# A change to a kernel

A Trainium2 kernel in Tile. Each change is traced through the code before it is run; then its result is given, and at the end why.

## The inputs

From the reference program:

~~~python
D_MODEL = 2048
BATCH = 1
SEQ = 256
DEPTH = 1
N_DIFF_HEADS = 8
DIFF_QK_DIM = 64
DIFF_V_DIM = 2 * DIFF_QK_DIM
N_DSA_HEADS = 8
DSA_HEAD_DIM = 128
N_IDX_HEADS = 16
IDX_DIM = 64
INDEX_TOPK = 256
D_FF = ((8 * D_MODEL // 3 + 255) // 256) * 256
ROPE_THETA = 500000.0
ROPE_FRACTION = 4
Q_BLOCK = 128
ADA_CHUNKS = 6
RMS_EPS = 1e-6
DIFF_Q = N_DIFF_HEADS * 2 * DIFF_QK_DIM
DIFF_K = N_DIFF_HEADS * 2 * DIFF_QK_DIM
DIFF_V = N_DIFF_HEADS * DIFF_V_DIM
DSA_Q = N_DSA_HEADS * DSA_HEAD_DIM
DSA_K = DSA_HEAD_DIM
DSA_V = DSA_HEAD_DIM
IDX_Q = N_IDX_HEADS * IDX_DIM
IDX_K = IDX_DIM
IDX_W = N_IDX_HEADS
PROJ_SIZES = (DIFF_Q, DIFF_K, DIFF_V, DSA_Q, DSA_K, DSA_V, IDX_Q, IDX_K, IDX_W)
PROJ_TOTAL = sum(PROJ_SIZES)
MIX_WIDTH = DIFF_V + N_DSA_HEADS * DSA_HEAD_DIM
kernel_name = "hybrid_diffattn_dsa_swiglu_adaln"
_drawn_inputs = setup_inputs
def setup_inputs(seed: int = 0) -> dict:
    key = jax.random.key(seed)
    ks = jax.random.split(key, 20)
    f32 = jnp.float32
    def nrm(k, shape, scale):
        return jax.random.normal(k, shape, f32) * scale
    def gain(k, shape):
        return 1.0 + 0.05 * jax.random.normal(k, shape, f32)
    x = jax.random.normal(ks[0], (BATCH, SEQ, D_MODEL), f32)
    c = jax.random.normal(ks[1], (BATCH, D_MODEL), f32)
    offset = jax.random.randint(ks[2], (BATCH, 1), 0, 1024, dtype=jnp.int32)
    positions = (jnp.arange(SEQ, dtype=jnp.int32)[None, :] + offset).astype(jnp.int32)
    return {
        "x": x,
        "c": c,
        "positions": positions,
        "w_ada": nrm(ks[3], (DEPTH, D_MODEL, ADA_CHUNKS * D_MODEL), 0.5 * D_MODEL ** -0.5),
        "b_ada": nrm(ks[4], (DEPTH, ADA_CHUNKS * D_MODEL), 0.02),
        "g_attn_pre": gain(ks[5], (DEPTH, D_MODEL)),
        "g_attn_post": gain(ks[6], (DEPTH, D_MODEL)),
        "g_ffn_pre": gain(ks[7], (DEPTH, D_MODEL)),
        "g_ffn_post": gain(ks[8], (DEPTH, D_MODEL)),
        "w_in": nrm(ks[9], (DEPTH, D_MODEL, PROJ_TOTAL), D_MODEL ** -0.5),
        "lambda_q1": nrm(ks[10], (DEPTH, DIFF_QK_DIM), 0.1),
        "lambda_k1": nrm(ks[11], (DEPTH, DIFF_QK_DIM), 0.1),
        "lambda_q2": nrm(ks[12], (DEPTH, DIFF_QK_DIM), 0.1),
        "lambda_k2": nrm(ks[13], (DEPTH, DIFF_QK_DIM), 0.1),
        "g_diff_sub": gain(ks[14], (DEPTH, DIFF_V_DIM)),
        "w_o": nrm(ks[15], (DEPTH, MIX_WIDTH, D_MODEL), MIX_WIDTH ** -0.5),
        "w_gate": nrm(ks[16], (DEPTH, D_MODEL, D_FF), D_MODEL ** -0.5),
        "w_up": nrm(ks[17], (DEPTH, D_MODEL, D_FF), D_MODEL ** -0.5),
        "w_down": nrm(ks[18], (DEPTH, D_FF, D_MODEL), D_FF ** -0.5),
    }
def setup_inputs(seed=0):
    import zlib
    import numpy as np
    out = dict(_drawn_inputs(seed))
    spreads = {}
    factors = {'g_attn_post': 3.584,
     'g_ffn_pre': 2.887,
     'g_ffn_post': 3.92,
     'lambda_q1': 8.0,
     'lambda_q2': 2.864,
     'g_diff_sub': 4.143}
    for name, (base, spread) in spreads.items():
        noise = np.random.default_rng([zlib.crc32(name.encode()), seed]).standard_normal(out[name].shape)
        drawn = base * np.exp(spread * noise) if base else spread * noise
        out[name] = __import__('jax').numpy.asarray(drawn.astype(out[name].dtype))
    for name, factor in factors.items():
        out[name] = (out[name] * factor).astype(out[name].dtype)
    return out
~~~

## The kernel

This version passes the check below. Parts that the changes do not touch are left out, as marked.

~~~python
import math
from contextlib import ExitStack
import numpy as np
import concourse.bacc as _bacc
import concourse.bass as bass
import concourse.tile as tile
from concourse import mybir
from concourse.bass_utils import run_bass_kernel_spmd as _run
from concourse.masks import make_identity
from concourse._compat import with_exitstack
F32 = mybir.dt.float32
F32R = mybir.dt.float32r
I32 = mybir.dt.int32
BF16 = mybir.dt.bfloat16
AF = mybir.ActivationFunctionType
ALU = mybir.AluOpType
AX = mybir.AxisListType
PSUM = bass.MemoryType.PSUM
P = 128
S = 256
T = 2
D = 2048
KT = D // P
NPROJ = 5456
DFF = 5632
EPS = 1e-6
NEG = -(2.0 ** 100)
TOPK = min(256, S // 4)
C_DQ, C_DK, C_DV, C_SQ, C_SK, C_SV, C_IQ, C_IK, C_IW = (
    0, 1024, 2048, 3072, 4096, 4224, 4352, 5376, 5440)
LAM_INIT = 0.8 - 0.6 * math.exp(-0.3 * 0)
IDX_SCALE = (16 ** -0.5) * (64 ** -0.5)
INV_FREQ = [float(np.float32(500000.0 ** (-(2 * i) / 32.0))) for i in range(16)]
TWO_PI = 2.0 * math.pi
GROUPS = (1, 1, 2, 4, 8)
A_DVE = ()
RATE = (1, 1, 1, 2)
ATT = 1
FRATE = 1
RAW = 5
WB = 3
AHEAD = 2
GF_EVERY = 2
NSPLIT = 4
# ... lines 45 to 48 left out
def layer(ctx, tc, x, c, positions, w_ada, b_ada, g_attn_pre, g_attn_post, g_ffn_pre,
# ... lines 50 to 52 left out
    PE, DVE, ACT, POOL, SP = nc.tensor, nc.vector, nc.scalar, nc.gpsimd, nc.sync
    uid = [0]
    def nm(s):
        uid[0] += 1
        return f"{s}{uid[0]}"
    const = ctx.enter_context(tc.tile_pool(name="const", bufs=1))
    wp = ctx.enter_context(tc.tile_pool(name="wp", bufs=1))
    big = ctx.enter_context(tc.tile_pool(name="big", bufs=1))
    mmp = ctx.enter_context(tc.tile_pool(name="mmp", bufs=4, space=PSUM))
    trp = ctx.enter_context(tc.tile_pool(name="trp", bufs=3, space=PSUM))
    adp = ctx.enter_context(tc.tile_pool(name="adp", bufs=1, space=PSUM))
    def mm_bank():
        return mmp.tile([P, 512], F32, tag="mm", name=nm("mm"))
    def tr_bank():
        return trp.tile([P, 512], F32, tag="tr", name=nm("tr"))
    def ct(shape, name, dt=F32):
        return const.tile(shape, dt, tag=name, name=name)
# ... lines 70 to 77 left out
    M = ct([P, 384], "mask", BF16)
    POOL.memset(M, 0.0)
    for c0 in (0, 256):
        POOL.affine_select(out=M[:, c0:c0 + P], in_=M[:, c0:c0 + P], pattern=[[-1, P]],
                           compare_op=ALU.is_ge, fill=NEG, base=0, channel_multiplier=1)
    warm = ct([P, 1], "warm")
    ACT.activation(warm, nhalf[:, 0:1], AF.Silu)
    sel = ct([P, 2], "sel")
# ... lines 86 to 88 left out
    R1 = wp.tile([64, P], F32, tag="hf", name="rows1", bufs=2)
# ... lines 90 to 92 left out
    xx = big.tile([P, 2, 4096], F32, tag="bigB", name="xx")
# ... lines 94 to 98 left out
    R2 = wp.tile([49, P], F32, tag="hf", name="rows2", bufs=2)
    pos_i = ct([P, T], "pos_i", I32)
    def late_rows():
        SP.dma_start(R2[0:16], g_ffn_pre[0].rearrange("(r p) -> r p", p=P))
        SP.dma_start(R2[16:48], b_rows[48:80])
        SP.dma_start(R2[48:49], g_diff_sub[0:1])
        SP.dma_start(pos_i, positions[0].rearrange("(t p) -> p t", p=P))
    def to_cols(rows, n, name):
        tr = tr_bank()
        PE.transpose(tr[:, :n], rows, ident[:n, :n])
        o = ct([P, n], name)
        DVE.tensor_copy(o, tr[:, :n])
        return o
# ... lines 112 to 115 left out
    def rstd(o, ss, n, width, eng=DVE):
        t_ = const.tile([P, n], F32, tag=f"rs{n}", name=nm("rs"), bufs=2)
        eng.tensor_scalar(t_, ss, 1.0 / width, EPS, op0=ALU.mult, op1=ALU.add)
        POOL.tensor_tensor(o, t_, nhalf[:, :n], op=ALU.pow)
    def wload(rows, k0, nk, c0, n, more=None):
        raw = wp.tile([P, 2048], F32, tag="raw", name=nm("raw"), bufs=RAW)
        rv = raw[:, :nk * n].rearrange("p (k n) -> p k n", n=n)
        SP.dma_start(rv, rows[k0 * P:(k0 + nk) * P, c0:c0 + n].rearrange("(k p) n -> p k n", p=P))
        parts = {}
        for a in range(0, nk, 2):
            m = min(2, nk - a)
            step = min(n, 1024 // m)
            for b in range(0, n, step):
                w = min(step, n - b)
                if more is not None and a + m == nk:
                    both = more.tile([P, 2, 1024], F32R, tag="part", name=nm("xhl"))
                    hi, lo = both[:, 0], both[:, 1]
                else:
                    hi = wp.tile([P, 1024], F32R, tag="whi", name=nm("whi"), bufs=WB)
                    lo = wp.tile([P, 1024], F32R, tag="wlo", name=nm("wlo"), bufs=WB)
                hv = hi[:, :m * w].rearrange("p (k n) -> p k n", n=w)
                lv = lo[:, :m * w].rearrange("p (k n) -> p k n", n=w)
                src = rv[:, a:a + m, b:b + w]
                ACT.activation(hv, src, AF.Copy)
                DVE.tensor_tensor(lv, src, hv.bitcast(F32), op=ALU.subtract)
                for i in range(m):
                    for q in range(0, w, 512):
                        e = min(q + 512, w)
                        parts[k0 + a + i, (b + q) // 512] = (hv[:, i, q:e], lv[:, i, q:e])
        return parts
    def mm3(ps, L, lk, t, whi, wlo, start, stop, pin=False):
        hi, lo = L[:, 0, lk, t * P:(t + 1) * P], L[:, 1, lk, t * P:(t + 1) * P]
        i = PE.matmul(ps, lhsT=hi, rhs=whi, start=start, stop=False)
        if pin:
            tc.keep_in_program_order(i)
        PE.matmul(ps, lhsT=hi, rhs=wlo, start=False, stop=False)
        PE.matmul(ps, lhsT=lo, rhs=whi, start=False, stop=stop)
    ada_w = w_ada[0]
    modA = ct([P, 2, KT], "modA")
    modF = ct([P, 2, KT], "modF")
    units, loaded, used, after = [], [0], [0], []
    def ada_block(col0s, n, on_pe, finish, brow=None):
        st = {}
        kk = 2048 // n
        nu = KT // kk
        nb = len(col0s)
        def new_acc(b):
            st["acc", b] = wp.tile([P, 1024], F32, tag="aacc", name=nm("aacc"), bufs=2)
        def load(b, u):
            if u == 0 and brow is not None and (b == 0 or not on_pe):
                new_acc(b)
                if not on_pe:
                    POOL.memset(st["acc", b][:, :n], 0.0)
                SP.dma_start(st["acc", b][0:1, :n], brow)
            raw = wp.tile([P, 2048], F32, tag="raw", name=nm("raw"), bufs=RAW)
            st[b, u] = raw.rearrange("p (k n) -> p k n", n=n)
            SP.dma_start(st[b, u], ada_w[u * kk * P:(u + 1) * kk * P, col0s[b]:col0s[b] + n]
                         .rearrange("(k p) n -> p k n", p=P))
        def use(b, u):
            if u == 0 and b == 0 and on_pe:
                st["ps"] = adp.tile([P, 512], F32, tag="ad", name=nm("ad"))
            if u == 0 and brow is None and not on_pe:
                new_acc(b)
            for i in range(kk):
                k = u * kk + i
                w = st[b, u][:, i, :]
                if on_pe:
                    j = k % 4
                    extra = brow is not None and j == 0
                    PE.matmul(st["ps"][32 * j:32 * j + 32, :n], lhsT=c33[:, k, 1 - b:33 - b], rhs=w,
                              start=(b == 0 and k < 4), stop=(b == nb - 1 and k >= 12 and not extra),
                              tile_position=(0, 32 * j))
                    continue
                acc = st["acc", b][:, :n]
                if k == 0 and brow is None:
                    DVE.tensor_scalar(acc, w, csil[:, 0:1], None, op0=ALU.mult)
                else:
                    DVE.scalar_tensor_tensor(acc, w, csil[:, k:k + 1], acc, op0=ALU.mult, op1=ALU.add)
            if u == nu - 1 and b == nb - 1:
                if on_pe:
                    if brow is None:
                        new_acc(0)
                    acc = st["acc", 0]
                    if brow is not None:
                        PE.matmul(st["ps"][0:32, :n], lhsT=ident[0:1, 0:32], rhs=acc[0:1, :n],
                                  start=False, stop=True, tile_position=(0, 0))
                    ACT.activation(acc[:, :n], st["ps"][:, :n], AF.Copy)
                    after.append(lambda: finish([acc]))
                else:
                    after.append(lambda: finish([st["acc", b] for b in range(nb)]))
        for b in range(nb):
            for u in range(nu):
                units.append((lambda b=b, u=u: load(b, u), lambda b=b, u=u: use(b, u)))
    def ada_loads():
        while loaded[0] < min(len(units), used[0] + AHEAD):
            units[loaded[0]][0]()
            loaded[0] += 1
    def ada_finish():
        while after:
            after.pop(0)()
    def ada_step(n=1):
        for _ in range(n):
            ada_finish()
            ada_loads()
            if used[0] < len(units):
                units[used[0]][1]()
                used[0] += 1
        ada_loads()
    def ada_until(n):
        if used[0] < n:
            ada_step(n - used[0])
        ada_finish()
    def ada_cols(dst, chunk, bcol, g, col, n, on_pe):
        m, k0 = n // P, col // P
        def finish(accs):
            ps = tr_bank()
            for i in range(m):
                if len(accs) == 1:
                    PE.matmul(ps[:, 2 * i:2 * i + 2], lhsT=accs[0][:, i * P:(i + 1) * P], rhs=sel,
                              start=True, stop=True)
                else:
                    for b in range(2):
                        PE.matmul(ps[:, 2 * i + b:2 * i + b + 1], lhsT=accs[b][:, i * P:(i + 1) * P],
                                  rhs=ones[:, 0:1], start=True, stop=True)
            d = dst[:, :, k0:k0 + m]
            DVE.tensor_tensor(d, ps[:, :2 * m].rearrange("p (m b) -> p b m", b=2),
                              bcol.rearrange("p (b k) -> p b k", b=2)[:, :, k0:k0 + m], op=ALU.add)
            DVE.scalar_tensor_tensor(d[:, 1], d[:, 1], 1.0, g[:, k0:k0 + m], op0=ALU.add, op1=ALU.mult)
        ada_block([chunk * D + col, (chunk + 1) * D + col], n, on_pe, finish)
    def ada_gate(G, chunk, col, n):
        c0 = chunk * D + col
        def finish(accs):
            for a in range(0, n, 512):
                ps = tr_bank()
                PE.matmul(ps, lhsT=ones, rhs=accs[0][:, a:a + 512], start=True, stop=True)
                g = G[:, col + a:col + a + 512]
                DVE.tensor_tensor(g, ps, g, op=ALU.mult)
        ada_block([c0], n, False, finish, b_ada[0:1, c0:c0 + n])
    ph1 = ExitStack()
    pp = ph1.enter_context(tc.tile_pool(name="pp", bufs=1))
    c33 = pp.tile([P, 528], F32, tag="nsel", name="c33").rearrange("p (k n) -> p k n", n=33)
    POOL.memset(c33, 0.0)
    DVE.tensor_copy(c33[:, :, 1], csil)
    ssx = ct([P, T], "ssx")
    rx = ct([P, T], "rx")
    for t in range(T):
        ACT.activation(xx[:, 1, 2048 * t:2048 * t + 2048], xs[:, t], AF.Square, accum_out=ssx[:, t:t + 1])
    rstd(rx, ssx, T, D)
    for t in range(T):
        DVE.tensor_scalar(xs[:, t], xs[:, t], rx[:, t:t + 1], None, op0=ALU.mult)
    for k0 in range(0, KT, 4):
        for t in range(T):
            tr = tr_bank()
# ... lines 269 to 272 left out
    def make_h(H, src, mod, k, qs=slice(0, S), lk=None, on_act=True):
        lk = k if lk is None else lk
        n = qs.stop - qs.start
        hf = wp.tile([P, S], F32, tag="hf", name=nm("hf"), bufs=2)
        hi, lo = H[:, 0, lk, qs], H[:, 1, lk, qs]
        if on_act:
            ACT.activation(hf[:, :n], src, AF.Identity, bias=mod[:, 0, k:k + 1], scale=mod[:, 1, k:k + 1])
            ACT.activation(hi, hf[:, :n], AF.Copy)
        else:
            ACT.activation(hi, src, AF.Identity, bias=mod[:, 0, k:k + 1], scale=mod[:, 1, k:k + 1])
            DVE.tensor_scalar(hf[:, :n], src, mod[:, 1, k:k + 1], mod[:, 0, k:k + 1],
                              op0=ALU.mult, op1=ALU.add)
        DVE.tensor_tensor(lo, hf[:, :n], hi.bitcast(F32), op=ALU.subtract)
    PR = pp.tile([P, T, NPROJ], F32, tag="PR", name="PR")
    Hs = {}
    def group_h(gi, k0, nk):
        H = pp.tile([P, 2, max(GROUPS[gi % 2::2]), S], F32R, tag=f"h{gi % 2}", name=nm("h"))
        for k in range(nk):
            make_h(H, xT[:, k0 + k, :], modA, k0 + k, lk=k)
        Hs[gi] = H
    lam_t = ct([P, 2], "lam_t")
    nlam = ct([P, 1], "nlam")
    def rope(t, c0, heads, d):
        rot = d // 4
        f = rot // 2
        n = heads * rot
        xv = PR[:, t, c0:c0 + heads * d].rearrange("p (h d) -> p h d", d=d)[:, :, :rot] \
            .rearrange("p h (s f) -> p h s f", s=2)
        cst, snt = (cs8, sn8) if f == 8 else (cs, sn)
        m = pp.tile([P, 2, P], F32, tag="on", name=nm("rp"), bufs=2)
        m1, m2 = m[:, 0], m[:, 1]
        v1 = m1[:, :n].rearrange("p (h s f) -> p h s f", s=2, f=f)
        v2 = m2[:, :n].rearrange("p (h s f) -> p h s f", s=2, f=f)
        DVE.tensor_tensor(v1, xv, cst[:, t, None, None, :].to_broadcast([P, heads, 2, f]), op=ALU.mult)
        for s in range(2):
            DVE.tensor_tensor(v2[:, :, s, :], xv[:, :, 1 - s, :],
                               snt[:, t, s, None, :].to_broadcast([P, heads, f]), op=ALU.mult)
        DVE.tensor_tensor(xv, v1, v2, op=ALU.add)
    score = pp.tile([P, 384], F32, tag="score", name="score")
    nselb = pp.tile([P, 384], BF16, tag="nselb", name="nselb")
    iwS = pp.tile([P, T, 16], F32, tag="iwS", name="iwS")
    ikT = pp.tile([P, S], F32, tag="ikT", name="ikT")
    skT = pp.tile([P, S], F32, tag="skT", name="skT")
    SEG = (slice(0, 128), slice(128, 384))
    acc_started = [False]
    def idx_keys():
        ik2 = pp.tile([P, T, 2, 64], F32, tag="on", name="ik2", bufs=2)
        tr = tr_bank()
        for t in range(T):
            src = PR[:, t, C_IK:C_IK + 64]
            DVE.tensor_copy(ik2[:, t], src[:, None, :].to_broadcast([P, 2, 64]))
            DVE.tensor_scalar(iwS[:, t], PR[:, t, C_IW:C_IW + 16], IDX_SCALE, None, op0=ALU.mult)
            PE.transpose(tr[:, t * P:(t + 1) * P], ik2[:, t].rearrange("p a b -> p (a b)"), ident)
        DVE.tensor_copy(ikT, tr[:, :S])
    def to_T(dst_cols, copy_eng=None):
        tr = tr_bank()
        for i, (t, c0) in enumerate(dst_cols):
            PE.transpose(tr[:, i * P:(i + 1) * P], PR[:, t, c0:c0 + P], ident)
        n = len(dst_cols) * P
        o = pp.tile([P, 512], F32, tag="qT", name=nm("qT"), bufs=2)
        ACT.activation(o[:, :n], tr[:, :n], AF.Copy)
        return o
    def idx_pairs(p0):
        st = {}
        def s0():
            st["q"] = to_T([(0, C_IQ + p0 * P), (1, C_IQ + p0 * P),
                            (0, C_IQ + (p0 + 1) * P), (1, C_IQ + (p0 + 1) * P)])
        def pair(j):
            sc = [tr_bank() for _ in range(2)]
            for t in range(T):
                for i in range(2):
                    r = slice(64 * i, 64 * i + 64)
                    PE.matmul(sc[i][:, SEG[t]], lhsT=st["q"][r, (2 * j + t) * P:(2 * j + t + 1) * P],
                              rhs=ikT[r, :P * (t + 1)], start=True, stop=True)
            for i in range(2):
                rl = pp.tile([P, 384], F32, tag="pT", name=nm("rl"), bufs=2)
                ACT.activation(rl, sc[i][:, :384], AF.Relu)
                h = 2 * (p0 + j) + i
                for t in range(T):
                    w = iwS[:, t, h:h + 1]
                    if not acc_started[0]:
                        DVE.tensor_scalar(score[:, SEG[t]], rl[:, SEG[t]], w, None, op0=ALU.mult)
                    else:
                        DVE.scalar_tensor_tensor(score[:, SEG[t]], rl[:, SEG[t]], w,
                                                 score[:, SEG[t]], op0=ALU.mult, op1=ALU.add)
                acc_started[0] = True
        return [s0, lambda: pair(0), lambda: pair(1)]
    jobs, newjobs, active = [], [], []
    def attn_step(admit=1):
        for _ in range(admit):
            if jobs:
                active.append(jobs.pop(0))
        for j in list(active):
            j.pop(0)()
            if not j:
                active.remove(j)
    def top_k():
        m8 = pp.tile([P, T, 8], F32, tag="m8", name="m8")
        nsel = pp.tile([P, 528], F32, tag="nsel", name="nsel")[:, :384]
        def head():
            tr = tr_bank()
            for t in range(T):
                PE.transpose(tr[:, t * P:(t + 1) * P], PR[:, t, C_SK:C_SK + P], ident)
            DVE.tensor_copy(skT, tr[:, :S])
            DVE.tensor_tensor(score, score, M, op=ALU.add)
        def rounds(r0):
            for r in range(r0, r0 + 2):
                for t in range(T):
                    src = (score if r == 0 else nsel)[:, SEG[t]]
                    DVE.max(m8[:, t], src)
                    DVE.match_replace(nsel[:, SEG[t]], m8[:, t], src, NEG)
        def tail():
            DVE.tensor_tensor(nsel, nsel, score, op=ALU.is_equal)
            DVE.tensor_scalar(nselb, nsel, NEG, None, op0=ALU.mult)
        return [head] + [lambda r=r: rounds(r) for r in range(0, TOPK // 8, 2)] + [tail]
    mixT = [None]
    mixed = set()
    def score_banks(mask, mms):
        sc = [tr_bank() for _ in range(2)]
        for i in range(2):
            PE.matmul(sc[i][:, :384], lhsT=identb, rhs=mask, start=True, stop=False)
        for t in range(T):
            for i in range(2):
                l, r = mms(i, t)
                PE.matmul(sc[i][:, SEG[t]], lhsT=l, rhs=r, start=False, stop=(t == T - 1))
        return sc
    def softmax_parts(sc, scale):
        s = pp.tile([P, 2, 384], F32, tag="sc", name=nm("s"), bufs=2)
        mx = pp.tile([P, 2, T], F32, tag="mx", name=nm("mx"), bufs=2)
        l = pp.tile([P, 2, T], F32, tag="l", name=nm("l"), bufs=2)
        for i in range(2):
            for t in range(T):
                DVE.tensor_reduce(mx[:, i, t:t + 1], sc[i][:, SEG[t]], axis=AX.X, op=ALU.max)
            DVE.tensor_scalar(mx[:, i], mx[:, i], -scale, None, op0=ALU.mult)
            for t in range(T):
                ACT.activation(s[:, i, SEG[t]], sc[i][:, SEG[t]], AF.Exp, bias=mx[:, i, t:t + 1],
                               scale=scale, accum_out=l[:, i, t:t + 1])
        return s, l
    def p_T(s2d):
        tr = tr_bank()
        for i in range(3):
            PE.transpose(tr[:, i * P:(i + 1) * P], s2d[:, i * P:(i + 1) * P], ident)
        o = pp.tile([P, 384], F32, tag="pT", name=nm("pT"), bufs=2)
        ACT.activation(o, tr[:, :384], AF.Copy)
        return o
    def dsa_pair(j):
        mt = mixT[0]
        c0 = C_SQ + 2 * j * P
        st = {}
        def s0():
            st["q"] = to_T([(0, c0), (1, c0), (0, c0 + P), (1, c0 + P)])
        def s1():
            qT = st["q"]
            sc = score_banks(nselb, lambda i, t: (qT[:, (2 * i + t) * P:(2 * i + t + 1) * P],
                                                  skT[:, :P * (t + 1)]))
            st["s"], st["l"] = softmax_parts(sc, 128 ** -0.5)
        def s2():
            s, l = st["s"], st["l"]
            DVE.reciprocal(l, l)
            for i in range(2):
                for t in range(T):
                    DVE.tensor_scalar(s[:, i, SEG[t]], s[:, i, SEG[t]], l[:, i, t:t + 1], None,
                                      op0=ALU.mult)
            st["p"] = [p_T(s[:, i]) for i in range(2)]
        def s3():
            o = tr_bank()
            v0, v1 = PR[:, 0, C_SV:C_SV + P], PR[:, 1, C_SV:C_SV + P]
            for i in range(2):
                pT, b = st["p"][i], 256 * i
                PE.matmul(o[:, b:b + P], lhsT=v0, rhs=pT[:, 0:128], start=True, stop=True)
                PE.matmul(o[:, b + P:b + 256], lhsT=v0, rhs=pT[:, 128:256], start=True, stop=False)
                PE.matmul(o[:, b + P:b + 256], lhsT=v1, rhs=pT[:, 256:384], start=False, stop=True)
            k = 8 + 2 * j
            ov = o.rearrange("p (k q) -> p k q", k=2)
            ACT.activation(mt[:, 0, k:k + 2, :], ov, AF.Copy)
            DVE.tensor_tensor(mt[:, 1, k:k + 2, :], ov, mt[:, 0, k:k + 2, :].bitcast(F32),
                              op=ALU.subtract)
            mixed.update((k, k + 1))
        return [s0, s1, s2, s3]
    def diff_head(h):
        mt = mixT[0]
        cq, ck, cv = C_DQ + h * P, C_DK + h * P, C_DV + h * P
        st = {}
        def s0():
            st["qk"] = to_T([(0, cq), (1, cq), (0, ck), (1, ck)])
        def s1():
            qk = st["qk"]
            sc = score_banks(M, lambda i, t: (qk[64 * i:64 * i + 64, t * P:(t + 1) * P],
                                              qk[64 * i:64 * i + 64, 256:256 + P * (t + 1)]))
            st["s"], st["l"] = softmax_parts(sc, 64 ** -0.5)
        def s2():
            s, l = st["s"], st["l"]
            rl = st["rl"] = pp.tile([P, 2, T], F32, tag="rcp", name=nm("rcp"), bufs=4)
            DVE.reciprocal(rl, l)
            w = pp.tile([P, T], F32, tag="w", name=nm("w"), bufs=2)
            DVE.scalar_tensor_tensor(w, l[:, 0, :], nlam, rl[:, 1, :], op0=ALU.mult, op1=ALU.mult)
            for t in range(T):
                DVE.scalar_tensor_tensor(s[:, 0, SEG[t]], s[:, 1, SEG[t]], w[:, t:t + 1],
                                         s[:, 0, SEG[t]], op0=ALU.mult, op1=ALU.add)
            st["a"] = p_T(s[:, 0])
        def s3():
            aT, rl = st["a"], st["rl"]
            v0, v1 = PR[:, 0, cv:cv + P], PR[:, 1, cv:cv + P]
            o = tr_bank()
            PE.matmul(o[:, 0:P], lhsT=aT[:, 0:128], rhs=v0, start=True, stop=True)
            PE.matmul(o[:, P:256], lhsT=aT[:, 128:256], rhs=v0, start=True, stop=False)
            PE.matmul(o[:, P:256], lhsT=aT[:, 256:384], rhs=v1, start=False, stop=True)
            on = st["on"] = pp.tile([P, T, P], F32, tag="on", name=nm("on"), bufs=2)
            ss = pp.tile([P, T], F32, tag="ss", name=nm("ss"), bufs=2)
            for t in range(T):
                ACT.activation(on[:, t], o[:, t * P:(t + 1) * P], AF.Square, scale=rl[:, 0, t:t + 1],
                               accum_out=ss[:, t:t + 1])
            rs = pp.tile([P, T], F32, tag="rsd", name=nm("rsd"), bufs=2)
            rstd(rs, ss, T, P)
            for t in range(T):
                DVE.tensor_scalar(on[:, t], o[:, t * P:(t + 1) * P], rl[:, 0, t:t + 1], rs[:, t:t + 1],
                                  op0=ALU.mult, op1=ALU.mult)
        def s4():
            tr = tr_bank()
            for t in range(T):
                PE.transpose(tr[:, t * P:(t + 1) * P], st["on"][:, t], ident)
            ACT.activation(mt[:, 0, h, :], tr[:, :S], AF.Copy, scale=g08)
            DVE.scalar_tensor_tensor(mt[:, 1, h, :], tr[:, :S], g08, mt[:, 0, h, :].bitcast(F32),
                                     op0=ALU.mult, op1=ALU.subtract)
            mixed.add(h)
        return [s0, s1, s2, s3, s4]
    Ga = big.tile([P, D], F32, tag="Ga", name="Ga")
    def attend(ci):
        c0 = ci * 512
        for t in range(T):
            if ci == 10:
                rope(t, C_IQ + 12 * 64, 5, 64)
            elif ci == 9:
                rope(t, C_IQ + 4 * 64, 8, 64)
            elif ci == 8:
                rope(t, C_IQ, 4, 64)
                rope(t, C_SK, 1, 128)
            elif ci in (6, 7):
                rope(t, c0, 4, 128)
            elif ci < 4:
                rope(t, c0, 8, 64)
        if ci == 10:
            idx_keys()
            newjobs.append(idx_pairs(6))
        elif ci == 9:
            newjobs.extend([idx_pairs(2), idx_pairs(4)])
        elif ci == 8:
            newjobs.extend([idx_pairs(0), top_k()])
        elif ci in (6, 7):
            newjobs.extend([dsa_pair(2 * (ci - 6) + j) for j in range(2)])
        elif ci in (2, 3):
            newjobs.extend([diff_head(4 * (ci - 2) + j) for j in range(4)])
    sizes = GROUPS
    need, k0 = [], 0
    for gi, nk in enumerate(sizes):
        k = k0
        while k < k0 + nk:
            w = next(w for w in (4, 2, 1) if w <= k0 + nk - k)
            ada_cols(modA, 0, bA, gA, k * P, w * P, gi not in A_DVE)
            k += w
        need.append(len(units))
        k0 += nk
    order = (0, 2, 4, 10, 9, 8, 1, 3, 5, 6, 7)
    while used[0] < need[0]:
        units[used[0]][0]()
        units[used[0]][1]()
        used[0] += 1
    loaded[0] = used[0]
    ada_finish()
    group_h(0, 0, sizes[0])
    late_rows()
    cols2 = to_cols(R2, 49, "cols2")
    gF, bF = cols2[:, 0:16], cols2[:, 16:48]
    g08 = ct([P, 1], "g08")
    DVE.tensor_scalar(g08, cols2[:, 48:49], 1.0 - LAM_INIT, None, op0=ALU.mult)
# ... lines 548 to 560 left out
    for cw in (CW1, CW2, CW3):
        DVE.scalar_tensor_tensor(ang, turn, -cw, ang, op0=ALU.mult, op1=ALU.add)
    for sgn in (1.0, -1.0):
        DVE.tensor_scalar(turn, ang, sgn * math.pi, sgn * -TWO_PI,
                          op0=ALU.is_gt if sgn > 0 else ALU.is_lt, op1=ALU.mult)
        DVE.tensor_tensor(ang, ang, turn, op=ALU.add)
    DVE.tensor_scalar(ang, ang, 3.1415925, -3.1415925, op0=ALU.min, op1=ALU.max)
    sn = ct([P, T, 2, 16], "sn")
# ... lines 569 to 572 left out
    DVE.tensor_tensor(cs, cs, cs, op=ALU.mult)
    DVE.tensor_scalar(cs, cs, -2.0, 1.0, op0=ALU.mult, op1=ALU.add)
    sn8 = ct([P, T, 2, 8], "sn8")
    cs8 = ct([P, T, 8], "cs8")
    DVE.tensor_copy(sn8.rearrange("p t s f -> p (t s) f"),
                    sn.rearrange("p t s f -> p (t s) f")[:, :, ::2])
    DVE.tensor_copy(cs8, cs[:, :, ::2])
    for b in range(2):
        ada_gate(Ga, 2, b * 1024, 1024)
    need_ga = len(units)
    for b in range(2):
        ada_cols(modF, 3, bF, gF, b * 1024, 1024, False)
        if b == 0:
            need_f1 = len(units)
    need_f2 = len(units)
    k0 = 0
    for gi, nk in enumerate(sizes):
        first, last = gi == 0, gi == len(sizes) - 1
        if last:
            mixT[0] = big.tile([P, 2, KT, S], F32R, tag="bigB", name="mixT")
            tc.keep_in_program_order(SP.dma_start(Ga, g_attn_post[0].partition_broadcast(P)))
        if gi == 2:
            lamv = wp.tile([P, 4, 64], F32, tag="hf", name="lamv", bufs=2)
            for i, lv in enumerate((lambda_q1, lambda_k1, lambda_q2, lambda_k2)):
                tc.keep_in_program_order(SP.dma_start(lamv[:, i, :], lv[0].partition_broadcast(P)))
        if gi == 3:
            for i in range(2):
                DVE.tensor_tensor(lamv[:, 2 * i], lamv[:, 2 * i], lamv[:, 2 * i + 1], op=ALU.mult)
                DVE.tensor_reduce(lam_t[:, i:i + 1], lamv[:, 2 * i], axis=AX.X, op=ALU.add)
            ACT.activation(lam_t, lam_t, AF.Exp)
            DVE.scalar_tensor_tensor(nlam, lam_t[:, 1:2], -LAM_INIT, lam_t[:, 0:1],
                                     op0=ALU.add, op1=ALU.subtract)
        W = {1: 2048, 2: 1024}.get(nk, 512)
        spans = [(c, min(W, NPROJ - c)) for c in range(0, NPROJ, W)]
        if last:
            spans = [(512 * ci, min(512, NPROJ - 512 * ci)) for ci in order]
        blocks = [(si, a) for si in range(len(spans)) for a in range(k0, k0 + nk, 4)]
        ns = len(blocks)
        banks = {}
        for bi, (si, a) in enumerate(blocks):
            s0, sw = spans[si]
            tl = wload(w_in[0], a, min(4, k0 + nk - a), s0, sw)
            for b in range(0, sw, 512):
                c0, n = s0 + b, min(512, sw - b)
                if a == k0:
                    banks[c0] = [mm_bank() for _ in range(T)]
                for k in range(a, min(a + 4, k0 + nk)):
                    whi, wlo = tl[k, b // 512]
                    for t in range(T):
                        mm3(banks[c0][t][:, :n], Hs[gi], k - k0, t, whi, wlo, k == k0, k == k0 + nk - 1)
                if a + 4 < k0 + nk:
                    continue
                for t in range(T):
                    dst = PR[:, t, c0:c0 + n]
                    if first:
                        ACT.activation(dst, banks[c0][t][:, :n], AF.Copy)
                    else:
                        DVE.tensor_tensor(dst, banks[c0][t][:, :n], dst, op=ALU.add)
                if last:
                    attend(c0 // 512)
            if last:
                ada_step(RATE[bi % len(RATE)])
                for _ in range(ATT):
                    attn_step()
                jobs.extend(newjobs)
                newjobs.clear()
            else:
                lo_, hi_ = need[gi], need[gi + 1]
                goal = lo_ + -(-(hi_ - lo_) * (bi + 1) // max(1, ns - 2))
                if used[0] < min(goal, hi_):
                    ada_step(min(goal, hi_) - used[0])
                elif bi == ns - 2:
                    ada_until(hi_)
                    group_h(gi + 1, k0 + nk, sizes[gi + 1])
        k0 += nk
    mt = mixT[0]
    ssy = ct([P, T, 4], "ssy")
    ry = ct([P, T], "ry")
    def post(bank, t, ci, G, ss, dst, prev=None):
        cs_ = slice(ci * 512, ci * 512 + 512)
        src = bank
        if prev is not None:
            DVE.tensor_tensor(dst[:, t, cs_], bank, dst[:, t, cs_], op=ALU.add)
            src = dst[:, t, cs_]
        j = tr_bank()
        ACT.activation(j, src, AF.Square, accum_out=ss[:, t, ci:ci + 1])
        DVE.tensor_tensor(dst[:, t, cs_], src, G[:, cs_], op=ALU.mult)
    def tail_pair(rows, L, kbase, nk, cs, banks, side, done):
        blocks = [(a, ci) for a in range(0, nk - 4, 4) for ci in cs]
        for a, ci in blocks:
            for (k, _), (whi, wlo) in wload(rows, kbase + a, 4, ci * 512, 512).items():
                for t in range(T):
                    mm3(banks[ci, t], *L(k - kbase), t, whi, wlo, k == kbase, False)
            side()
        tl = {ci: wload(rows, kbase + nk - 4, 4, ci * 512, 512, ph2 if ci == cs[1] else None)
              for ci in cs}
        for t in range(T):
            for ci in cs:
                for (k, _), (whi, wlo) in tl[ci].items():
                    mm3(banks[ci, t], *L(k - kbase), t, whi, wlo, k == kbase, k == kbase + nk - 1,
                        pin=True)
            done[0](t)
        for t in range(T):
            done[1](t)
    def side():
        ada_step(1)
        for _ in range(ATT):
            attn_step()
    def need_mix(ks):
        while not mixed.issuperset(ks):
            attn_step()
    banks = {(ci, t): mm_bank() for ci in (0, 1) for t in range(T)}
    for a in (0, 4, 8, 12):
        need_mix(range(a, a + 4))
        for ci in (0, 1):
            for (k, _), (whi, wlo) in wload(w_o[0], a, 4, ci * 512, 512).items():
                for t in range(T):
                    mm3(banks[ci, t], mt, k, t, whi, wlo, k == 0, k == KT - 1)
            side()
    while jobs or active:
        attn_step()
    ph1.close()
    ph2 = ctx.enter_context(tc.tile_pool(name="ph2", bufs=1))
    x1 = ph2.tile([P, T, D], F32, tag="x1", name="x1")
    for t in range(T):
        tc.keep_in_program_order(SP.dma_start(x1[:, t], xd[:, t]))
    y = ph2.tile([P, T, D], F32, tag="y", name="y")
    ada_until(need_ga)
    for ci in (0, 1):
        for t in range(T):
            post(banks[ci, t], t, ci, Ga, ssy, y)
    H2 = ph2.tile([P, 2, KT, S], F32R, tag="h2", name="h2")
    sst = ct([P, T], "sst")
# ... lines 706 to 708 left out
    dg = [ph2.tile([P, P], F32, tag=f"dg{t}", name=f"dg{t}") for t in range(T)]
    def h2_tiles(t, k0, k1):
        for k in range(k0, k1, 4):
            tr = tr_bank()
            for i in range(4):
                PE.matmul(tr[:, i * P:(i + 1) * P], lhsT=x1[:, t, (k + i) * P:(k + i + 1) * P],
                          rhs=dg[t], start=True, stop=True)
            for i in range(4):
                make_h(H2, tr[:, i * P:(i + 1) * P], modF, k + i, slice(t * P, (t + 1) * P),
                       on_act=i % 2 == 1)
    def residual(t):
        for ci in (2, 3):
            post(banks[ci, t], t, ci, Ga, ssy, y)
        DVE.tensor_reduce(sst[:, t:t + 1], ssy[:, t], axis=AX.X, op=ALU.add)
        rstd(ry[:, t:t + 1], sst[:, t:t + 1], 1, D)
        for h in range(2):
            hs = slice(1024 * h, 1024 * h + 1024)
            DVE.scalar_tensor_tensor(x1[:, t, hs], y[:, t, hs], ry[:, t:t + 1], x1[:, t, hs],
                                     op0=ALU.mult, op1=ALU.add)
            ACT.activation(y[:, t, hs], x1[:, t, hs], AF.Square, accum_out=ss1[:, t, h:h + 1])
        POOL.tensor_tensor(sss[:, t:t + 1], ss1[:, t, 0:1], ss1[:, t, 1:2], op=ALU.add)
        rstd(r1[:, t:t + 1], sss[:, t:t + 1], 1, D, POOL)
        POOL.tensor_scalar(dg[t], ident, r1[:, t:t + 1], None, op0=ALU.mult)
    def first_half(t):
        if t == 0:
            ada_until(need_f1)
        h2_tiles(t, 0, 8)
    banks = {(ci, t): mm_bank() for ci in (2, 3) for t in range(T)}
    tail_pair(w_o[0], lambda k: (mt, k), 0, KT, (2, 3), banks, side, (residual, first_half))
    Gf = big.tile([P, D], F32, tag="Ga", name="Gf")
    tc.keep_in_program_order(SP.dma_start(Gf, g_ffn_post[0].partition_broadcast(P)))
    ssf = ct([P, T, 4], "ssf")
    NG = (4, 4, 3)
    fc = 0
    for gi, ng in enumerate(NG):
        gT = big.tile([P, 2, 16, S], F32R, tag="bigB", name=nm("gT"))
        def gslot(k):
            return gT, k
        parts = {}
        if gi == 0:
            part = [ph2.tile([P, 8, 512], F32, tag="y", name="part"),
                    ph2.tile([P, 8, 512], F32, tag="part", name="part2") if NSPLIT > 2 else None]
# ... lines 751 to 768 left out
        for lc in range(ng):
            c0 = fc * 512
            sil = []
            for wi, w in enumerate((w_gate, w_up)):
# ... lines 773 to 780 left out
                for t in range(T):
# ... lines 782 to 785 left out
                    if wi == 0:
                        s_ = ph2.tile([P, 512], F32, tag="sil", name=nm("sil"), bufs=3)
# ... lines 788 to 801 left out
        if gi == 0:
            ff = ph2.tile([P, T, D], F32, tag="y", name="ff")
        def partial(bank, t, ci):
            dst = ff[:, t, ci * 512:ci * 512 + 512]
            if gi == 0:
                ACT.activation(dst, bank, AF.Copy)
            else:
                DVE.tensor_tensor(dst, bank, dst, op=ALU.add)
        kbase = (fc - ng) * 4
        nk = ng * 4
        last = gi == len(NG) - 1
        for ci in range(2 if last else 4):
# ... lines 814 to 825 left out
    def finish_out(t):
        for ci in (2, 3):
            post(banks[ci, t], t, ci, Gf, ssf, ff, prev=True)
        DVE.tensor_reduce(sst[:, t:t + 1], ssf[:, t], axis=AX.X, op=ALU.add)
        rstd(ry[:, t:t + 1], sst[:, t:t + 1], 1, D)
        for ci in range(4):
            cs_ = slice(ci * 512, ci * 512 + 512)
            DVE.scalar_tensor_tensor(ff[:, t, cs_], ff[:, t, cs_], ry[:, t:t + 1], x1[:, t, cs_],
                                     op0=ALU.mult, op1=ALU.add)
            SP.dma_start(od[:, t, cs_], ff[:, t, cs_])
    banks = {(ci, t): mm_bank() for ci in (2, 3) for t in range(T)}
    tail_pair(w_down[0], gslot, kbase, nk, (2, 3), banks, lambda: None, (finish_out, lambda t: None))
NAMES = ("x", "c", "positions", "w_ada", "b_ada", "g_attn_pre", "g_attn_post", "g_ffn_pre",
         "g_ffn_post", "w_in", "lambda_q1", "lambda_k1", "lambda_q2", "lambda_k2",
         "g_diff_sub", "w_o", "w_gate", "w_up", "w_down")
def kernel(**inputs):
    arrays = {n: np.ascontiguousarray(inputs[n]) for n in NAMES}
    nc = _bacc.Bacc("TRN2", target_bir_lowering=False, num_devices=1)
    args = [nc.dram_tensor(f"in_{n}_dram", a.shape, mybir.dt.from_np(a.dtype),
                           kind="ExternalInput").ap() for n, a in arrays.items()]
    o = nc.dram_tensor("out_0_dram", (1, S, D), F32, kind="ExternalOutput").ap()
    with tile.TileContext(nc, schedule_with_timeline_sim=True) as tc:
        layer(tc, *args, o)
    r = _run(nc, [{f"in_{n}_dram": a for n, a in arrays.items()}], core_ids=[0])
    return r.results[0]["out_0_dram"]
~~~

## The check

Each version is built for the chip and then run in the instruction-level simulator with its race detector on. The run must end, and the outputs must be finite and agree with the reference within bounds. A version can fail by a data race, a semaphore race, a deadlock, NaN or inf, wrong values, a read of memory that it has not written, or a refusal by the build. The simulator fills memory that was never written with NaN and refuses most reads of bytes that still belong to an earlier tile. Tile gives a tile its slot at its first write; tiles of one tag take their slots in the order in which the code first writes them, while other ready work may be reordered; a deadlock over slots is found when the kernel is built.

## Change 1, to the kernel above

~~~diff
--- before.py
+++ after.py
@@ -34,8 +34,8 @@
 TWO_PI = 2.0 * math.pi
 GROUPS = (1, 1, 2, 4, 8)
 A_DVE = ()
-RATE = (1, 1, 1, 2)
-ATT = 1
+RATE = (1,)
+ADMIT = 2
 FRATE = 1
 RAW = 5
 WB = 3
@@ -242,7 +242,7 @@
                               bcol.rearrange("p (b k) -> p b k", b=2)[:, :, k0:k0 + m], op=ALU.add)
             DVE.scalar_tensor_tensor(d[:, 1], d[:, 1], 1.0, g[:, k0:k0 + m], op0=ALU.add, op1=ALU.mult)
         ada_block([chunk * D + col, (chunk + 1) * D + col], n, on_pe, finish)
-    def ada_gate(G, chunk, col, n):
+    def ada_gate(G, chunk, col, n, on_pe=False):
         c0 = chunk * D + col
         def finish(accs):
             for a in range(0, n, 512):
@@ -250,7 +250,7 @@
                 PE.matmul(ps, lhsT=ones, rhs=accs[0][:, a:a + 512], start=True, stop=True)
                 g = G[:, col + a:col + a + 512]
                 DVE.tensor_tensor(g, ps, g, op=ALU.mult)
-        ada_block([c0], n, False, finish, b_ada[0:1, c0:c0 + n])
+        ada_block([c0], n, on_pe, finish, b_ada[0:1, c0:c0 + n])
     ph1 = ExitStack()
     pp = ph1.enter_context(tc.tile_pool(name="pp", bufs=1))
     c33 = pp.tile([P, 528], F32, tag="nsel", name="c33").rearrange("p (k n) -> p k n", n=33)
@@ -356,14 +356,22 @@
                         DVE.scalar_tensor_tensor(score[:, SEG[t]], rl[:, SEG[t]], w,
                                                  score[:, SEG[t]], op0=ALU.mult, op1=ALU.add)
                 acc_started[0] = True
+            done.add(("idx", p0 + j))
         return [s0, lambda: pair(0), lambda: pair(1)]
     jobs, newjobs, active = [], [], []
-    def attn_step(admit=1):
+    done = set()
+    def attn_step(admit=ADMIT):
         for _ in range(admit):
             if jobs:
                 active.append(jobs.pop(0))
         for j in list(active):
-            j.pop(0)()
+            what = j[0]
+            if isinstance(what, tuple):
+                if not done.issuperset(what[0]):
+                    continue
+                what = what[1]
+            what()
+            j.pop(0)
             if not j:
                 active.remove(j)
     def top_k():
@@ -384,7 +392,8 @@
         def tail():
             DVE.tensor_tensor(nsel, nsel, score, op=ALU.is_equal)
             DVE.tensor_scalar(nselb, nsel, NEG, None, op0=ALU.mult)
-        return [head] + [lambda r=r: rounds(r) for r in range(0, TOPK // 8, 2)] + [tail]
+            done.add("sel")
+        return [({("idx", i) for i in range(8)}, head)] + [lambda r=r: rounds(r) for r in range(0, TOPK // 8, 2)] + [tail]
     mixT = [None]
     mixed = set()
     def score_banks(mask, mms):
@@ -408,11 +417,12 @@
                 ACT.activation(s[:, i, SEG[t]], sc[i][:, SEG[t]], AF.Exp, bias=mx[:, i, t:t + 1],
                                scale=scale, accum_out=l[:, i, t:t + 1])
         return s, l
-    def p_T(s2d):
+    def p_T(s2d, o=None):
         tr = tr_bank()
         for i in range(3):
             PE.transpose(tr[:, i * P:(i + 1) * P], s2d[:, i * P:(i + 1) * P], ident)
-        o = pp.tile([P, 384], F32, tag="pT", name=nm("pT"), bufs=2)
+        if o is None:
+            o = pp.tile([P, 384], F32, tag="pT", name=nm("pT"), bufs=2)
         ACT.activation(o, tr[:, :384], AF.Copy)
         return o
     def dsa_pair(j):
@@ -448,11 +458,14 @@
             DVE.tensor_tensor(mt[:, 1, k:k + 2, :], ov, mt[:, 0, k:k + 2, :].bitcast(F32),
                               op=ALU.subtract)
             mixed.update((k, k + 1))
-        return [s0, s1, s2, s3]
+        return [s0, ({"sel"}, s1), s2, s3]
+    heads = {}
     def diff_head(h):
         mt = mixT[0]
         cq, ck, cv = C_DQ + h * P, C_DK + h * P, C_DV + h * P
         st = {}
+        if not heads:
+            heads["a"] = pp.tile([P, 5, 384], F32, tag="h1", name="aT")
         def s0():
             st["qk"] = to_T([(0, cq), (1, cq), (0, ck), (1, ck)])
         def s1():
@@ -462,16 +475,18 @@
             st["s"], st["l"] = softmax_parts(sc, 64 ** -0.5)
         def s2():
             s, l = st["s"], st["l"]
-            rl = st["rl"] = pp.tile([P, 2, T], F32, tag="rcp", name=nm("rcp"), bufs=4)
+            rl = st["rl"] = pp.tile([P, 2, T], F32, tag="rcp", name=nm("rcp"), bufs=6)
             DVE.reciprocal(rl, l)
             w = pp.tile([P, T], F32, tag="w", name=nm("w"), bufs=2)
             DVE.scalar_tensor_tensor(w, l[:, 0, :], nlam, rl[:, 1, :], op0=ALU.mult, op1=ALU.mult)
             for t in range(T):
                 DVE.scalar_tensor_tensor(s[:, 0, SEG[t]], s[:, 1, SEG[t]], w[:, t:t + 1],
                                          s[:, 0, SEG[t]], op0=ALU.mult, op1=ALU.add)
-            st["a"] = p_T(s[:, 0])
+            p_T(s[:, 0], heads["a"][:, h % 5])
+            done.add(("a", h))
         def s3():
-            aT, rl = st["a"], st["rl"]
+            done.add(("v", h))
+            aT, rl = heads["a"][:, h % 5], st["rl"]
             v0, v1 = PR[:, 0, cv:cv + P], PR[:, 1, cv:cv + P]
             o = tr_bank()
             PE.matmul(o[:, 0:P], lhsT=aT[:, 0:128], rhs=v0, start=True, stop=True)
@@ -495,7 +510,8 @@
             DVE.scalar_tensor_tensor(mt[:, 1, h, :], tr[:, :S], g08, mt[:, 0, h, :].bitcast(F32),
                                      op0=ALU.mult, op1=ALU.subtract)
             mixed.add(h)
-        return [s0, s1, s2, s3, s4]
+        free = {("v", h - 5)} if h >= 5 else set()
+        return [s0, s1, (free, s2)], [({("a", h)}, s3), s4]
     Ga = big.tile([P, D], F32, tag="Ga", name="Ga")
     def attend(ci):
         c0 = ci * 512
@@ -521,7 +537,12 @@
         elif ci in (6, 7):
             newjobs.extend([dsa_pair(2 * (ci - 6) + j) for j in range(2)])
         elif ci in (2, 3):
-            newjobs.extend([diff_head(4 * (ci - 2) + j) for j in range(4)])
+            for j in range(4):
+                h = 4 * (ci - 2) + j
+                qk, heads[h] = diff_head(h)
+                newjobs.append(qk)
+        elif ci in (4, 5):
+            newjobs.extend([heads[4 * (ci - 4) + j] for j in range(4)])
     sizes = GROUPS
     need, k0 = [], 0
     for gi, nk in enumerate(sizes):
@@ -532,7 +553,7 @@
             k += w
         need.append(len(units))
         k0 += nk
-    order = (0, 2, 4, 10, 9, 8, 1, 3, 5, 6, 7)
+    order = (10, 9, 8, 0, 2, 4, 6, 7, 1, 3, 5)
     while used[0] < need[0]:
         units[used[0]][0]()
         units[used[0]][1]()
@@ -577,13 +598,14 @@
     DVE.tensor_copy(sn8.rearrange("p t s f -> p (t s) f"),
                     sn.rearrange("p t s f -> p (t s) f")[:, :, ::2])
     DVE.tensor_copy(cs8, cs[:, :, ::2])
-    for b in range(2):
-        ada_gate(Ga, 2, b * 1024, 1024)
+    ada_gate(Ga, 2, 0, 512, True)
+    ada_gate(Ga, 2, 512, 512, True)
+    ada_gate(Ga, 2, 1024, 1024)
     need_ga = len(units)
     for b in range(2):
-        ada_cols(modF, 3, bF, gF, b * 1024, 1024, False)
-        if b == 0:
-            need_f1 = len(units)
+        ada_cols(modF, 3, bF, gF, b * 512, 512, True)
+    need_f1 = len(units)
+    ada_cols(modF, 3, bF, gF, 1024, 1024, False)
     need_f2 = len(units)
     k0 = 0
     for gi, nk in enumerate(sizes):
@@ -632,8 +654,7 @@
                     attend(c0 // 512)
             if last:
                 ada_step(RATE[bi % len(RATE)])
-                for _ in range(ATT):
-                    attn_step()
+                attn_step()
                 jobs.extend(newjobs)
                 newjobs.clear()
             else:
@@ -676,18 +697,17 @@
             done[1](t)
     def side():
         ada_step(1)
-        for _ in range(ATT):
-            attn_step()
+        attn_step()
     def need_mix(ks):
         while not mixed.issuperset(ks):
             attn_step()
     banks = {(ci, t): mm_bank() for ci in (0, 1) for t in range(T)}
-    for a in (0, 4, 8, 12):
+    for a in (8, 12, 0, 4):
         need_mix(range(a, a + 4))
         for ci in (0, 1):
             for (k, _), (whi, wlo) in wload(w_o[0], a, 4, ci * 512, 512).items():
                 for t in range(T):
-                    mm3(banks[ci, t], mt, k, t, whi, wlo, k == 0, k == KT - 1)
+                    mm3(banks[ci, t], mt, k, t, whi, wlo, k == 8, k == 7)
             side()
     while jobs or active:
         attn_step()
~~~

### Trace

1. The diff, hunk by hunk.
 - `RATE = (1,)`, with `ADMIT = 2` replacing `ATT`: one ada unit per block, and two jobs admitted per `attn_step`.
 - `ada_gate` gains `on_pe`. Its PE form uses the PSUM tag "ad" and `c33`.
 - `attn_step` accepts guarded steps, and a `done` set is added.
 - `top_k` waits for eight idx pairs. Its tail adds "sel".
 - `p_T` can write a given destination. `dsa_pair` s1 waits for "sel".
 - `diff_head` is split in two, with one `aT` tile [P,5,384] under tag "h1". `rcp` goes to 6 buffers.
 - `attend` queues the value halves at ci 4 and 5. `order` changes.
 - Ada blocks after the last group: two 512 gates on PE, one 1024 gate on DVE, two 512 modF column blocks on PE, one 1024 on DVE.
 - w_o runs in order 8, 12, 0, 4, with start at k==8 and stop at k==7.

2. Does `aT` fit tag "h1"? `group_h` makes that tag with max(1,4)=4, so 2·4·256·4 = 8192 B. `aT` takes 5·384·4 = 7680 B. The last group (gi=4) uses "h0", and H of gi=3 has its last matmul before any `diff_head`. This closes at `tag=f"h{gi % 2}"`.

3. The job schedule by hand. The last group has nk=8, so there are 2 blocks per span and 22 blocks, with `attend` on odd bi.
 - bi1 queues idx6, bi3 queues idx2 and idx4, and bi5 queues idx0 and top_k.
 - At bi8 idx0's pair(1) adds ("idx",1). top_k follows it in `active`, so `head` runs at bi8, rounds run at bi9 to bi12, and the tail at bi13.
 - Q0..Q3 are queued at bi9, V0..V3 at bi11, D0 and D1 at bi13, D2 and D3 at bi15, Q4..Q7 at bi19, V4..V7 at bi21.
 - "sel" is set at bi13, before D0 s1 at bi15. The guards all come true, so the Python loops end.

4. Can two jobs in lockstep exhaust a slot?
 - D0 s2 and D1 s2 both run at bi16 and make four "pT" tiles with 2 slots. D1's two ACT copies stay blocked, holding two of the three "tr" banks. D2 s0 and D3 s0 pass one after the other through the third bank. D0 s3 then takes it at bi17 and frees both pT slots.
 - V0 and V1 hold both "on" slots when `rope` for ci 6 comes. V0 s4 does not depend on that rope, so it can go ahead.
 - Both are inversions without a cycle.

5. `rcp` and `aT` reuse: Q4..Q7 keep four `rl` tiles against 6 slots. Q5's s2 rewrites `aT` slot 0 only after ("v",0), added in V0's s3 at bi12, and its matmuls are traced in that same call. This is sound.

6. w_o accumulation: `wload` yields ascending k inside each quartet, so k runs 8..15 and then 0..7. Start falls on 8 and stop on 7. `need_mix(8..11)` is already met by D0 and D1, and V4..V7 finish in the sides of a=8 and a=12. The flags are right.

7. The PE gate: `extra` withholds stop at k=12. The row matmul adds `acc[0:1]` into `ps[0:32]` with `ident[0:1, 0:32]`, so only row 0 gets the bias. With `nb` = 1 and b=0, `c33[:, k, 1:33]` has csil in column 0. The other rows are zero, and `ones` sums the four quadrants' first rows. The values are sound.

8. Who else owns the bytes of `c33`? It is `pp.tile([P, 528], F32, tag="nsel", name="c33")` with bufs=1. `top_k` makes `nsel = pp.tile([P, 528], F32, tag="nsel", name="nsel")`, which has the same single slot. In the old code every PE ada unit lay within `need[4]`, before the last group, because gates and modF passed False. Now `on_pe` units lie beyond that point. When do they read `c33`?

9. Counting units from `need[4]`: the used count is exactly there when the last group begins, since steps are capped at `hi_`.
 - Gate 512 on PE: kk=4, 4 units each, so units 0-7.
 - Gate 1024 on DVE: 8 units, 8-15.
 - modF 512 on PE: two columns of 4 units, twice, so units 16-31.
 - modF 1024 on DVE: units 32-47.
 At one unit per block, bi0..bi7 read `c33`, bi16..bi21 read it again (units 16-21), and the w_o sides take units 22-29. Units 30 and 31 fall in the first sides of `tail_pair`.

10. The first write of `nsel` is `DVE.match_replace(nsel[:, SEG[t]], ...)` at bi9. Its slot belongs to `c33` until all of `c33`'s readers finish, and the last is unit 31, traced far later. Can unit 31 run early by reordering, as in step 4?
 - Its weights come through tag "raw" with 5 slots, first written in code order, behind the `wload` of w_o.
 - w_o's first products read `mt` for k=8..11, which need dsa s3, then `nselb`, then `nsel`.
 - While those wait, the w_o parts keep the three "whi" and "wlo" slots. The ACT copies behind them stall, so the raw tiles stay held.
 - Later raw loads, including those of units 24 to 31, cannot get slots. From a=8 to unit 31 the code needs far more than five raw tiles.
 So `nsel` waits for `c33`, `c33` for unit 31, unit 31 for a raw slot, that slot for the w_o matmuls, and those for `nsel`. The cycle closes.

11. One more effect of the same count: units 30 and 31 read `c33` after `ph1.close()`, whose pool space goes to `ph2`. `x1`'s pinned load and later ph2 tiles may need that space, which is a second wait against a late reader. It would be the same kind of fault only if that late reader also waited for a ph2 tile. If the builder let the old tile go, it would be a read of another tile's bytes.

12. Weighing: the job logic, the flags and the `aT` tile hold up. The shared slot of `c33` and `nsel` does not. The cycle depends on no timing, so the build's slot scheduling should meet it first, before any simulation. A stale read of `c33` ranks second. The forecast is a deadlock over slots.

Verdict before the run: it deadlocks (chance of passing: 3 in 100).

### Result

The version deadlocked.

~~~text
DeadlockException: Deadlock detected!
Tile nsel_1922 (needed by I-2219, InstMatchReplace from kernel.py::391) is waiting for a slot of tag 'nsel' (without tag= or offset=, a tile's tag is its name) of pool 'pp' (bufs=1); all of that tag's slots are held by c33_117.
Tile whi681_3453 (needed by I-3455, InstActivation from kernel.py::139) is waiting for a slot of tag 'whi' of pool 'wp' (bufs=3); all of that tag's slots are held by whi647_3317, whi649_3321, whi679_3449.
Tile raw730_3725 (needed by I-3726, InstDMACopy from kernel.py::172) is waiting for a slot of tag 'raw' of pool 'wp' (bufs=5); all of that tag's slots are held by raw678_3447, raw703_3549, raw713_3607, raw719_3647, raw725_3687.
If the tiles on a line above must be live at the same time, raise bufs= for their tag or give some of them another tag.
  line 867, in kernel: with tile.TileContext(nc, schedule_with_timeline_sim=True) as tc:
~~~

## Trying a fix

Steps 8 to 10 found it: I-2219 needs tag 'nsel' for nsel_1922, c33_117 holds that one slot, and the 'whi' and 'raw' lines show the queues before the late readers. Both tiles need their own slots, and step 11's readers must precede ph1.close().

~~~diff
--- before.py
+++ after.py
@@ -254,5 +254,5 @@
     ph1 = ExitStack()
     pp = ph1.enter_context(tc.tile_pool(name="pp", bufs=1))
-    c33 = pp.tile([P, 528], F32, tag="nsel", name="c33").rearrange("p (k n) -> p k n", n=33)
+    c33 = pp.tile([P, 528], F32, tag="c33", name="c33").rearrange("p (k n) -> p k n", n=33)
     POOL.memset(c33, 0.0)
     DVE.tensor_copy(c33[:, :, 1], csil)
@@ -312,6 +312,6 @@
     nselb = pp.tile([P, 384], BF16, tag="nselb", name="nselb")
     iwS = pp.tile([P, T, 16], F32, tag="iwS", name="iwS")
-    ikT = pp.tile([P, S], F32, tag="ikT", name="ikT")
-    skT = pp.tile([P, S], F32, tag="skT", name="skT")
+    ikT = wp.tile([P, S], F32, tag="hf", name="ikT", bufs=2)
+    skT = wp.tile([P, S], F32, tag="hf", name="skT", bufs=2)
     SEG = (slice(0, 128), slice(128, 384))
     acc_started = [False]
@@ -377,5 +377,5 @@
     def top_k():
         m8 = pp.tile([P, T, 8], F32, tag="m8", name="m8")
-        nsel = pp.tile([P, 528], F32, tag="nsel", name="nsel")[:, :384]
+        nsel = pp.tile([P, 384], F32, tag="nsel", name="nsel")
         def head():
             tr = tr_bank()
@@ -712,4 +712,5 @@
     while jobs or active:
         attn_step()
+    ada_until(need_f1)
     ph1.close()
     ph2 = ctx.enter_context(tc.tile_pool(name="ph2", bufs=1))
~~~

Separate tags remove the wait of nsel on c33. Separate slots cost 1536 B more in pp, while ikT and skT give back 2048 B by using the two hf slots, idle between the last group_h and h2_tiles. Units 30 and 31 now precede the close, so ph2 waits on no later reader. The remaining risk is a hidden slot inversion among the lockstep jobs, or an hf user in a left-out line. Chance of passing: 77 in 100.

The patched version passed the check.

The run confirms that the build and the check pass, not on a chip, with all hunks together; none was tested alone. The patch cures the fault. No run shows that "step 11's readers must precede ph1.close()", and it can apply only while `c33` stays in `pp`; a pool that outlives `pp` is another place to mend. Given up is the overlap of units 30 and 31 with `tail_pair`. That "hf" is idle leans on left-out lines.

## Why change 1 failed

A tile gets a slot of its tag at its first write, and only after the last reader of the tile that held it; this follows from Tile's release of a tile, which depends on all of its accessors. That last reader must therefore not depend on the new tile's first write. In the earlier passing kernel every PE unit lay before `need[4]`, so `c33` had no reader left when `nsel` was written.

On a chip. The build stops while the instructions are being ordered, so no program exists and nothing reaches a chip.

The trace in hindsight. Steps 8 to 10 decided it: shared slot, unit count, cycle through the raw slots. The counts recompute: 22 blocks, units 0-7 and 16-31, first `nsel` write at bi9, eight w_o sides.

One detail is false. Step 10 says "Later raw loads, including those of units 24 to 31, cannot get slots". The message shows `raw703`, `raw713`, `raw719` and `raw725` holding slots after `raw678`, and only `raw730` waiting. Counting names, `raw730` is likely unit 29's load, so units 24 to 28 likely got theirs.

The message lists no "tr", "pT" or "on" tile, so step 4's doubts are not this stop, and the patched version passed with those jobs unchanged. Step 11's late reads after `ph1.close()` were not reached; the patched version uses units 30 and 31 before the close, so no run tested them.

To carry over. When a change adds later readers to a tile, list the tiles that later need its slot and check that the old tile's last reader does not depend, directly or through other work, on the new tile's first write.
